# A change to a kernel

A Trainium2 kernel in raw Bass. Each change is traced through the code before it is run; then its result is given, and at the end why.

## The inputs

From the reference program:

~~~python
D_MODEL = 1024
BATCH = 1
SEQ = 512
DEPTH = 1
N_META = 16
BLOCK = 128
PAD = BLOCK - N_META
HEAD_DIM = 64
N_HEADS_A = 8
N_KV_A = 2
GROUP_A = N_HEADS_A // N_KV_A
WINDOW = 128
N_HEADS_B = 8
T5_BUCKETS = 32
T5_MAX_DIST = 128
PEER_HEADS = 8
PEER_NKEYS = 128
PEER_EXPERTS = PEER_NKEYS * PEER_NKEYS
PEER_DQ = 256
PEER_TOPK = 16
PEER_CHUNK = 128
LN_EPS = 1e-5
NEG = -1e30
DEEPNORM_ALPHA = (2 * DEPTH) ** 0.25
DEEPNORM_BETA = (8 * DEPTH) ** -0.25
FORGET_BIAS = 3.0
W_QA = N_HEADS_A * HEAD_DIM
W_KA = N_KV_A * HEAD_DIM
W_B = N_HEADS_B * HEAD_DIM
IN_SIZES = (W_QA, W_KA, W_KA, W_B, W_B, W_B, N_HEADS_B, D_MODEL, D_MODEL)
IN_VALUE_COLS = (False, False, True, False, False, True, False, False, False)
IN_COLS = W_QA + 2 * W_KA + 3 * W_B + N_HEADS_B + 2 * D_MODEL
kernel_name = 'hybrid_swa_fox_peer_block'
_drawn_inputs = setup_inputs
def setup_inputs(seed: int = 0) -> dict:
    key = jax.random.key(seed)
    ks = jax.random.split(key, 24)
    f32 = jnp.float32
    D = D_MODEL
    beta = DEEPNORM_BETA
    nrm = lambda k, shape, s: jax.random.normal(k, shape, f32) * s
    x = nrm(ks[0], (BATCH, SEQ, D), 1.0)
    meta_tokens = nrm(ks[1], (N_META, D), 1.0)
    emb_ln_g = 1.0 + nrm(ks[2], (D,), 0.02)
    emb_ln_b = nrm(ks[3], (D,), 0.02)
    rel_bias = nrm(ks[4], (T5_BUCKETS, N_HEADS_A), 0.5)
    in_keys = jax.random.split(ks[5], len(IN_SIZES))
    w_in = jnp.concatenate(
        [nrm(kk, (DEPTH, D, n), D ** -0.5 * (beta if isv else 1.0))
         for kk, n, isv in zip(in_keys, IN_SIZES, IN_VALUE_COLS)], axis=-1)
    b_in = nrm(ks[6], (DEPTH, IN_COLS), 0.02)
    f0 = W_QA + 2 * W_KA + 3 * W_B
    b_in = b_in.at[:, f0:f0 + N_HEADS_B].add(FORGET_BIAS)
    attn_sinks = nrm(ks[7], (DEPTH, N_HEADS_A), 0.5)
    w_pa = nrm(ks[8], (DEPTH, W_QA, D), W_QA ** -0.5 * beta)
    w_pb = nrm(ks[9], (DEPTH, W_B, D), W_B ** -0.5 * beta)
    w_o = nrm(ks[10], (DEPTH, D, D), D ** -0.5 * beta)
    ln1_g = 1.0 + nrm(ks[11], (DEPTH, D), 0.02)
    ln1_b = nrm(ks[12], (DEPTH, D), 0.02)
    peer_wq = nrm(ks[13], (DEPTH, D, PEER_HEADS * PEER_DQ), D ** -0.5)
    peer_subkeys = nrm(ks[14], (DEPTH, PEER_HEADS, 2, PEER_NKEYS, PEER_DQ // 2), (PEER_DQ // 2) ** -0.5)
    peer_u = nrm(ks[15], (DEPTH, PEER_EXPERTS, D), D ** -0.5 * beta)
    peer_v = nrm(ks[16], (DEPTH, PEER_EXPERTS, D), beta)
    ln2_g = 1.0 + nrm(ks[17], (DEPTH, D), 0.02)
    ln2_b = nrm(ks[18], (DEPTH, D), 0.02)
    return {'x': x, 'meta_tokens': meta_tokens, 'emb_ln_g': emb_ln_g, 'emb_ln_b': emb_ln_b,
            'rel_bias': rel_bias, 'w_in': w_in, 'b_in': b_in, 'attn_sinks': attn_sinks,
            'w_pa': w_pa, 'w_pb': w_pb, 'w_o': w_o, 'ln1_g': ln1_g, 'ln1_b': ln1_b,
            'peer_wq': peer_wq, 'peer_subkeys': peer_subkeys, 'peer_u': peer_u, 'peer_v': peer_v,
            'ln2_g': ln2_g, 'ln2_b': ln2_b}
def setup_inputs(seed=0):
    import zlib
    import numpy as np
    out = dict(_drawn_inputs(seed))
    spreads = {}
    factors = {'meta_tokens': 21.143,
     'rel_bias': 3.852,
     'attn_sinks': 64.0,
     'ln2_g': 8.243,
     'ln2_b': 8.334}
    for name, (base, spread) in spreads.items():
        noise = np.random.default_rng([zlib.crc32(name.encode()), seed]).standard_normal(out[name].shape)
        drawn = base * np.exp(spread * noise) if base else spread * noise
        out[name] = __import__('jax').numpy.asarray(drawn.astype(out[name].dtype))
    for name, factor in factors.items():
        out[name] = (out[name] * factor).astype(out[name].dtype)
    return out
~~~

## The kernel

This version passes the check below. Parts that the changes do not touch are left out, as marked.

~~~python
from contextlib import ExitStack
import numpy as np
import concourse.bass as bass
from concourse import mybir
P = 128
D = 1024
SEQ = 512
META = 16
COLS = SEQ + META
HALF = COLS // 2
KT = D // P
NBLK = SEQ // P
HEADS = 8
HD = 64
NKEYS = 128
TOPK = 16
BUCKETS = 32
EPS = 1e-5
ALPHA = 2.0 ** 0.25
NEG = -1e30
LOWEST = -3.0e38
GATE_SCALE = 2.0 ** 15
RING = 4
N_PROJ = 18
B_GATE = N_PROJ + 1
QUAD = 32
N_EARLY = 3
N_MERGE = 24
N_OUT = 8
N_PQ = 16
FIRST_MERGE = N_PROJ
N_GATE = 2 * KT - 1
SIDE_GATES = N_GATE - 2
FIRST_MIX = FIRST_MERGE + 2 * KT
FIRST_OUT = FIRST_MERGE + N_MERGE
FIRST_PQ = FIRST_OUT + N_OUT
FIRST_U = FIRST_PQ + N_PQ
FIRST_V = FIRST_U + NKEYS
UNITS = 2 * NBLK * HEADS
EXTRA = 16
PARTS = P // EXTRA
DENSE = SEQ - P - EXTRA
LAST = FIRST_V + NKEYS
PADDED = 64
CHUNK = 8
BATCHES = DENSE // CHUNK
STORED = 16
STORES = DENSE // STORED
STORE_PARTS = 4
VGROUP = 8
GATE_PARTS = 4
PART = -(-23 // GATE_PARTS)
GATHERS = 7
SLOTS = HEADS * TOPK
MORE = SLOTS // PARTS
COLUMNS = SLOTS + MORE
NEAR, FAR_COLS = 4, 4
CANDS = NEAR * TOPK + (TOPK - NEAR) * FAR_COLS
DECODE = [4, 16, 48, 84]
TURN = [None, 21, 57, 93]
BATCH_AT = [23 + 2 * b for b in range(16)] + [59 + 2 * b for b in range(16)] + [95 + b for b in range(14)]
LOW_BY_ACT = 32
GATE_AT = [at + (3 if b < LOW_BY_ACT else 2) for b, at in enumerate(BATCH_AT)]
SEARCHES = sorted([(FIRST_PQ + 4 + 2 * h, FIRST_PQ + 5 + 2 * h, 0, h) for h in range(HEADS)] +
# ... lines 65 to 67 left out
UNIT_FIRST = [first for first, _, _, _ in SEARCHES]
UNIT_SECOND = [second for _, second, _, _ in SEARCHES]
DOT, AXPY = 0, 1
HALF_SLOTS = SLOTS // 2
ITEMS = ([(DOT, j) for j in range(HALF_SLOTS)] +
# ... lines 73 to 77 left out
DOTS_DONE = [max(i + 1 for i, it in enumerate(ITEMS) if it == (DOT, j)) for j in range(COLUMNS)]
COEF = 16
FIRST_ROWS = 0
# ... lines 81 to 87 left out
    for at in DECODE:
# ... lines 89 to 91 left out
    for at in BATCH_AT:
# ... lines 93 to 96 left out
    for at in TURN[1:]:
# ... lines 98 to 111 left out
AHEAD = 3
ITEMS_AT = [0]
# ... lines 114 to 119 left out
ALU = mybir.AluOpType
ACT = mybir.ActivationFunctionType
AX = mybir.AxisListType
C_ID, C_MASK, C_IOTA, C_IOTA16, C_EPS, C_ONE, C_SUM = 0, 128, 256, 384, 400, 401, 402
C_COLS = 402 + EXTRA
class Chain:
    def __init__(self, eng, sem):
        self.eng, self.sem, self.n, self.past = eng, sem, 0, 0
    def mark(self, ins):
        ins.then_inc(self.sem, 1)
        self.n += 1
    def settle(self):
        self.eng.wait_ge(self.sem, self.n + self.past)
    def settle_apart(self, memset, spare):
        self.settle()
        memset(spare, 0.0)
    def link(self, ins):
        self.mark(ins)
        self.settle()
    def loop(self, i, each):
        self.start, self.each, self.past = self.n, each, i * each
    def end(self, times):
        assert self.n - self.start == self.each, (self.n - self.start, self.each)
        self.n = self.start + self.each * times
        self.past = 0
def unit_of(u):
    window = u < UNITS // 2
    n, h = (u % (UNITS // 2)) // HEADS, u % HEADS
    tile, half = (h // 4 * 2 + h % 2, h // 2 % 2) if window else (h // 2, h % 2)
    return window, n, h, tile, half
def pieces_of(u):
    window, n, _, _, _ = unit_of(u)
    if window:
        return [(0, META, None), (META, P, 0)] if n == 0 else [(0, P, n - 1), (P, P, n)]
    return [(0, META, None)] + [(META + P * b, P, b) for b in range(n + 1)]
def width_of(u):
    c, k, _ = pieces_of(u)[-1]
    return c + k
PAIRED = UNITS // 2
STEPS = [(u, u + 1) for u in range(0, PAIRED, 2)] + [(u,) for u in range(PAIRED, UNITS)]
N_STEPS = len(STEPS)
def placed(s):
    return [(u, i * width_of(u)) for i, u in enumerate(STEPS[s])]
def pieces_at(s):
    return [(u, first + c, keys, b) for u, first in placed(s) for c, keys, b in pieces_of(u)]
def has_meta(s):
    return sum(b is None for _, _, _, b in pieces_at(s))
TILES = [3] * 24 + [2] * 8 + [3, 3, 3, 3, 2, 2, 1, 2] + [2, 2, 1, 0, 2, 2, 2, 2]
def tiles_before(s):
    return sum(TILES[:s])
def slab_ended(s):
    done, before = tiles_before(s + 1) // KT, tiles_before(s) // KT
    return done - 1 if 0 <= s < N_STEPS and done > before else None
def paired_step(s):
    return s >= NBLK
def meta_slot(s, i):
    return (s // 2 % 2, s % 2) if paired_step(s) else (s % 2, i)
def block_ended(s):
    return STEPS[s][-1] // HEADS if 0 <= s < N_STEPS and STEPS[s][-1] % HEADS == HEADS - 1 else None
def build(nc, x, meta, consts, buckets, outside, norm_cols, b_cols, rel_bias, sinks, w_forget, w_proj, w_merge, w_out,
          w_pq, subkeys, u_exp, v_exp, u_rows, norm_rows, out):
    ctx = ExitStack()
    with ctx:
        def sem(name):
            return ctx.enter_context(nc.semaphore(name))
        def place(stack, **specs):
            return [stack.enter_context(nc.sbuf_tensor(n, s, t)) for n, (s, t) in specs.items()]
# ... lines 187 to 202 left out
        acc, = place(ctx, acc=([P, KT, SEQ], F32))
# ... lines 204 to 217 left out
                                              sexp=([P, UNITS], F32), snk=([P, 2, HEADS], F32))
                with ExitStack() as v:
                    relb, buck, wrow = place(v, relb=([BUCKETS, HEADS], F32), buck=([BUCKETS, 3 * P], F32),
                                             wrow=([HEADS, 2, 3 * P], F32))
                early_gates, = place(t, early_gates=([P, N_GATE // 2, SEQ], F32))
            gate, mix = place(s, gate=([P, 2, 2, SEQ], F32), mix=([P, 2, 2, SEQ], F32))
            m_hi, m_lo = place(s, m_hi=([P, KT, SEQ], F32R), m_lo=([P, KT, SEQ], F32R))
            r_tok, = place(s, r_tok=([P, NBLK, D], F32))
        with ExitStack() as s:
            stats1, mv1, rs1 = place(s, stats1=([P, NBLK, 30], F32), mv1=([P, NBLK, 2], F32), rs1=([P, 5, NBLK], F32))
        with ExitStack() as s:
            h_row, y_row = place(s, h_row=([P, D], F32), y_row=([P, D], F32))
            y_more, = place(s, y_more=([P, D], F32))
            dots, coef, idx, g_row = place(s, dots=([P, COLUMNS], F32), coef=([P, COLUMNS], F32),
                                           idx=([P, COLUMNS], U32), g_row=([P, COLUMNS], F32))
            idx_last, = place(s, idx_last=([P, SLOTS], U32))
            keys, best, gsum = place(s, keys=([P, 2, SLOTS], F32), best=([P, 2, SLOTS], F32), gsum=([P, 3, HEADS], F32))
            iabT, gT_hi, gT_lo, iota_h = place(s, iabT=([P, P // CHUNK, 2, CHUNK], F16), gT_hi=([P, P], F16),
                                                   gT_lo=([P, P], F32), iota_h=([P, NKEYS, 2], F16))
# ... lines 237 to 265 left out
        eq = y_more[:, :].bitcast(F16).rearrange("p (h j i) -> p h j i", h=HEADS, i=TOPK)
        psS = ctx.enter_context(nc.psum_tensor("psS", [P, 2, 2 * SEQ], F32))
        psT = ctx.enter_context(nc.psum_tensor("psT", [P, 2 * SEQ], F32))
        psO = ctx.enter_context(nc.psum_tensor("psO", [P, 2, SEQ], F32))
        banks = [psS[:, 0, 0:SEQ], psS[:, 0, SEQ:], psS[:, 1, 0:SEQ], psS[:, 1, SEQ:],
                 psT[:, 0:SEQ], psT[:, SEQ:], psO[:, 0, :], psO[:, 1, :]]
        def out_bank(m):
            return (m + 4) % KT
        def sum_cols(k, t, count=1):
            if k >= KT - 2:
                return banks[0 if k == KT - 2 else 2][:, t * P:(t + 1) * P]
            at = (t % 2 * 2 + k % 2) * P
            return banks[((4, 5), (6, 7), (1, 3))[k // 2][t // 2]][:, at:at + count * P]
        def unit_bank(k):
            return banks[(4, 5, 7)[k % 3]]
        wide = [psS[:, 0, :], psS[:, 1, :], psT[:, :], psO[:, :, :].rearrange("p o q -> p (o q)")]
        w_dram = nc.dram_tensor("w_dram", [P, HEADS, 3 * P], F32).ap()
        c_dram = nc.dram_tensor("c_dram", [HEADS, COLS], F32).ap()
        sc_dram = nc.dram_tensor("sc_dram", [NBLK, P, 2 * HEADS * NKEYS], F32).ap()
        gelu_dram = nc.dram_tensor("gelu_dram", [NKEYS, P, DENSE], F32).ap()
        gates_dram = nc.dram_tensor("gates_dram", [NKEYS // VGROUP, P, STORES, VGROUP * STORED], F32).ap()
        idx_dram = nc.dram_tensor("idx_dram", [EXTRA, SLOTS], U32).ap()
        g_dram = nc.dram_tensor("g_dram", [EXTRA, SLOTS], F32).ap()
# ... lines 289 to 291 left out
        hi_done, lo_done, slab_used = sem("hi_done"), sem("lo_done"), sem("slab_used")
# ... lines 293 to 298 left out
            sem("z_done"), sem("soft_done"), sem("c_done"), sem("c_out"), sem("ck_in"), sem("c_turned"))
        w_mm, w_done, w_stored, biasA_in = sem("w_mm"), sem("w_done"), sem("w_stored"), sem("biasA_in")
        v_turned, v_ready = sem("v_turned"), sem("v_ready")
        s_mm, nmax_done, exp_done, p_done, p_turned, pT_done, pM_done = (
            sem("s_mm"), sem("nmax_done"), sem("exp_done"), sem("p_done"), sem("p_turned"), sem("pT_done"), sem("pM_done"))
        pv_mm, o_hi_done, o_lo_done = sem("pv_mm"), sem("o_hi_done"), sem("o_lo_done")
        gate_in_done = sem("gate_in_done")
        gate_done, mix_done, m_hi_done, m_lo_done = sem("gate_done"), sem("mix_done"), sem("m_hi_done"), sem("m_lo_done")
        x_half = sem("x_half")
        r_done, h_done = sem("r_done"), sem("h_done")
        r_turned, r_stats_done, var1_done, std1_done = sem("r_turned"), sem("r_stats_done"), sem("var1_done"), sem("std1_done")
        rs1_done, unit_dve, unit_act, unit_turned = (
            sem("rs1_done"), sem("unit_dve"), sem("unit_act"), sem("unit_turned"))
        sk_hi_done, sk_done, pq_hi_done, pq_lo_done, sc_mm, sc_done = (
            sem("sk_hi_done"), sem("sk_done"), sem("pq_hi_done"), sem("pq_lo_done"), sem("sc_mm"), sem("sc_done"))
        gelu_done, now_used, decoded = sem("gelu_done"), sem("now_used"), sem("decoded")
        sc_out, now_in = [sem(f"sc_out{r}") for r in range(2)], [sem(f"now_in{r}") for r in range(2)]
        gelu_out = [sem(f"gelu_out{r}") for r in range(RING)]
        less_done, g_exp_done, g_done, idx_turned, gT_hi_done, idx_done = (
# ... lines 318 to 333 left out
        def staging(q):
            return (q + STORES) % 2
        stores_of = [sum(staging(q) == r for q in range(STORES)) for r in range(2)]
        def slab_source(n):
            if n < FIRST_MERGE:
                return w_proj[n]
            if n < FIRST_OUT:
                return w_merge[n - FIRST_MERGE]
            if n < FIRST_PQ:
                return w_out[n - FIRST_OUT]
            if n < FIRST_U:
                return w_pq[n - FIRST_PQ]
            if n < FIRST_V:
                return u_exp[n - FIRST_U]
            return v_exp[n - FIRST_V]
        def load(sp, n):
            if n >= RING:
                sp.wait_ge(lo_done, n - RING + 1)
            sp.dma_start(raw[:, n % RING, :], slab_source(n)).then_inc(landed[n % RING], 16)
        def split_hi(act, n):
            act.wait_ge(landed[n % RING], 16 * (n // RING + 1))
            if n >= RING:
                act.wait_ge(slab_used, n - RING + 1)
            nc.scalar.activation(hi[:, n % RING, :], raw[:, n % RING, :], ACT.Copy).then_inc(hi_done, 1)
        def split_lo(dve, n):
            dve.wait_ge(hi_done, n + 1)
            nc.vector.tensor_tensor(lo[:, n % RING, :], raw[:, n % RING, :], hi[:, n % RING, :].bitcast(F32),
                                    ALU.subtract).then_inc(lo_done, 1)
        def pq_bank(q):
            return banks[(1, 3, 6, 7)[q]] if q < 4 else banks[2 * (q % 2)]
        def split_product(out_ap, w_h, w_l, x_h, x_l, start, stop):
            nc.tensor.matmul(out_ap, w_h, x_l, start=start, stop=False)
            nc.tensor.matmul(out_ap, w_l, x_h, start=False, stop=False)
            return nc.tensor.matmul(out_ap, w_h, x_h, start=False, stop=stop)
        def slab_parts(slot, k):
            return hi[:, slot, k * P:(k + 1) * P], lo[:, slot, k * P:(k + 1) * P]
        def gate_bank(v):
            return psS[:, v % 2, SEQ:] if v < SIDE_GATES else psO[:, N_GATE - 1 - v, :]
        def gate_input(v):
            half = N_GATE // 2
            return early_gates[:, v, :] if v < half else late_gates[:, v - half, :]
        def exp_count(s):
            return sum(2 if unit_of(u)[0] else 1 for step in STEPS[:s + 1] for u in step)
        def meta_count(s):
            return sum(has_meta(t) > 0 for t in range(s + 1))
        @block.sync
        def _(sp):
# ... lines 381 to 393 left out
            for n in range(RING, LAST):
# ... lines 395 to 417 left out
                if 0 <= v < NKEYS:
# ... lines 419 to 421 left out
                    sp.dma_start(gel_in[:, v % RING, :], gelu_dram[v]).then_inc(gel_in_s[v % RING], 16)
            sp.wait_ge(slab_used, FIRST_V)
            sp.dma_start(gain_shift[:, :, :].rearrange("p r d -> p (r d)"),
                         norm_rows.rearrange("r d -> (r d)").partition_broadcast(P)).then_inc(rows_in, 16)
# ... lines 426 to 428 left out
            for c in range(2):
                cols = slice(c * D // 2, (c + 1) * D // 2)
                sp.wait_ge(tok_done, NBLK + c)
                sp.dma_start(out[(NBLK - 1) * P:, cols], tok[:, NBLK - 1, cols]).then_inc(out_sent, 16)
            sp.wait_ge(out_sent, 16 * (NBLK + 1))
        @block.gpsimd
        def _(pool):
            pool.wait_ge(w_done, 1)
            pool.dma_start(w_dram.rearrange("q h m -> h q m"),
                           wrow[:, 0, :].unsqueeze(1).to_broadcast([HEADS, P, 3 * P])).then_inc(w_stored, 16)
            pool.wait_ge(w_stored, 16)
            skewed = bass.AP(w_dram.tensor, P - 1, [[3 * P * HEADS - 1, P], [3 * P, HEADS], [1, 2 * P]])
            pool.dma_start(biasA[:, :, :], skewed).then_inc(biasA_in, 16)
            pool.wait_ge(c_done, 1)
            pool.dma_start(c_dram[:, 0:META], logf[:, 5, SEQ:COLS]).then_inc(c_out, 16)
            pool.dma_start(c_dram[:, META:COLS], logf[:, 5, 0:SEQ]).then_inc(c_out, 16)
            pool.wait_ge(c_out, 32)
            pool.wait_ge(xT_done, KT)
            pool.dma_start(ckB[:, :, :].rearrange("p h c -> p (h c)"),
                           c_dram.rearrange("h c -> (h c)").partition_broadcast(P)).then_inc(ck_in, 16)
            pool.wait_ge(r_done, N_OUT)
            pool.dma_start(sk_raw[:, :, :], subkeys).then_inc(keys_in, 16)
            for q in range(N_PQ):
                pool.wait_ge(sc_done, q + 1)
                pool.dma_start(sc_dram[:, :, q * NKEYS:(q + 1) * NKEYS].rearrange("t p k -> p t k"),
                               sc[:, q % 2, :].rearrange("p (t k) -> p t k", t=NBLK)).then_inc(sc_out[q % 2], 16)
            pool.wait_ge(idx_done, 1)
            for i, (kind, j) in enumerate(ITEMS):
                if i >= GATHERS:
                    pool.wait_ge(item_done, i - GATHERS + 1)
                if (kind, j) == (DOT, SLOTS):
                    pool.wait_ge(more_idx_in, 16)
                nc.gpsimd.indirect_dma_start(
                    out=gat[:, i % GATHERS, :], out_offset=None, in_=u_rows if kind == DOT else v_rows,
                    in_offset=bass.IndirectOffsetOnAxis(idx[:, j:j + 1], 0)).then_inc(gat_in[i % GATHERS], 16)
            pool.wait_ge(rest_inv, 1)
            rest_rs, t1, var = rs2[:, 3, 1:NBLK], rs2[:, 2, 1:NBLK], rs2[:, 4, 1:NBLK]
            pool_own = Chain(pool, pool_step)
# ... lines 467 to 472 left out
        def _(act):
# ... lines 474 to 511 left out
            for b in range(NBLK + 1):
                act.wait_ge(v_turned, b + 1)
                if b < NBLK:
                    nc.scalar.activation(vN[:, b, :], psS[:, b % 2, 0:640], ACT.Copy).then_inc(v_ready, 1)
                else:
                    nc.scalar.activation(vM[:, :], psT[0:META, 0:640], ACT.Copy).then_inc(v_ready, 1)
            def gate_inputs(v):
                act.wait_ge(slab_used, FIRST_MERGE + v + 1)
                tile = B_GATE + 8 * (v % 2) + v // 2
                nc.scalar.activation(gate_input(v), gate_bank(v), ACT.Identity,
                                     bias=bcol[:, tile:tile + 1]).then_inc(gate_in_done, 1)
            for s in range(N_STEPS + 4):
# ... lines 524 to 538 left out
                if 1 <= s <= N_STEPS:
# ... lines 540 to 542 left out
                    cols = P * sum(b is not None for _, _, _, b in pieces_at(s - 1))
                    nc.scalar.activation(pT[:, (s - 1) % 3, 0:cols], psT[:, 0:cols], ACT.Copy).then_inc(pT_done, 1)
                    if has_meta(s - 1):
                        metas = has_meta(s - 1)
# ... lines 547 to 562 left out
            for m in range(KT):
# ... lines 564 to 566 left out
                for j in range(2):
                    if 2 * m + j < N_GATE:
                        nc.scalar.activation(gate[:, m % 2, j, :], gate_input(2 * m + j), ACT.Sigmoid).then_inc(gate_done, 1)
                    else:
                        act.wait_ge(slab_used, FIRST_MERGE + N_GATE + 1)
                        nc.scalar.activation(gate[:, m % 2, j, :], psS[:, 1, j * SEQ:(j + 1) * SEQ], ACT.Sigmoid,
                                             bias=bcol[:, B_GATE + 8 * j + m:B_GATE + 8 * j + m + 1]).then_inc(gate_done, 1)
                act.wait_ge(mix_done, m + 1)
                nc.scalar.activation(m_hi[:, m, :], mix[:, m % 2, 0, :], ACT.Copy).then_inc(m_hi_done, 1)
            for m in range(N_OUT):
                split_hi(act, FIRST_OUT + m + AHEAD)
            act.wait_ge(var1_done, 1)
            nc.scalar.activation(rs1[:, 0, :], mv1[:, :, 1], ACT.Sqrt, bias=eps).then_inc(std1_done, 1)
            act.wait_ge(rs1_done, 1)
            for k in (0, 4):
# ... lines 582 to 609 left out
            def gate_exp(t):
                act.wait_ge(less_done, t + 1)
                nc.scalar.activation(best[:, t % 2, :], best[:, t % 2, :], ACT.Exp).then_inc(g_exp_done, 1)
            def rows_of_first_block():
                act.wait_ge(row_turned, 1)
                nc.scalar.activation(h_row[:, :], wide[2], ACT.Copy)
                nc.scalar.activation(h_more, wide[3].rearrange("p (k d) -> p k d", k=KT), ACT.Copy)
                nc.scalar.activation(y_row[:, :], wide[2], ACT.Copy, scale=ALPHA).then_inc(row_done, 1)
            def evacuate_batch(b):
                act.wait_ge(G_mm, b + 1)
                chunk, part = b // (STORED // CHUNK), b % (STORED // CHUNK)
                if part == 0 and chunk >= 2:
                    act.wait_ge(gates_out[staging(chunk)], 16 * STORE_PARTS * (chunk // 2))
                nc.scalar.activation(gates[:, staging(chunk), :, part * CHUNK:(part + 1) * CHUNK],
                                     wide[2 + b % 2].rearrange("p (c b) -> p b c", c=CHUNK), ACT.Copy,
                                     scale=1.0 / GATE_SCALE).then_inc(G_act, 1)
            def store_part(i):
                q, part = i // STORE_PARTS, i % STORE_PARTS
                act.wait_ge(G_act, (q + 1) * (STORED // CHUNK))
                r, share = staging(q), NKEYS // VGROUP // STORE_PARTS
                groups = slice(part * share, (part + 1) * share)
                act.dma_start(gates_dram[groups, :, q, :].rearrange("g a k -> a g k"),
                              gates[:, r, groups.start * VGROUP:groups.stop * VGROUP, :].rearrange(
                                  "a (g b) t -> a g (b t)", b=VGROUP)).then_inc(gates_out[r], 16)
            def hot_low_parts(b):
                r, at = b % 2, b * CHUNK % P
                act.wait_ge(hotAB_done, b + 1)
                for c in range(CHUNK):
                    last = nc.scalar.activation(hotG_lo[:, r, c // 2, :, c % 2], hotAB[:, r, CHUNK // 2 + c // 2, :, c % 2],
                                                ACT.Copy,
                                                scale=gT_lo[:, at + c:at + c + 1])
                last.then_inc(hot_lo_done, 1)
            def store_last_block():
                act.wait_ge(g_done, NBLK - 1)
                act.dma_start(idx_dram, idx_last[P - EXTRA:P, :]).then_inc(more_out, 16)
                act.dma_start(g_dram, best[P - EXTRA:P, (NBLK - 1) % 2, :]).then_inc(more_out, 16)
            def load_more():
                act.wait_ge(more_out, 32)
                act.dma_start(idx[:, SLOTS:COLUMNS], idx_dram.rearrange("t (s c) -> (t s) c", s=PARTS)).then_inc(
                    more_idx_in, 16)
                act.dma_start(g_row[:, SLOTS:COLUMNS], g_dram.rearrange("t (s c) -> (t s) c", s=PARTS)).then_inc(
                    more_g_in, 16)
            def gelu_of_dots(c):
                act.wait_ge(item_done, DOTS_DONE[COEF * (c + 1) - 1])
                cols = slice(COEF * c, COEF * (c + 1))
                nc.scalar.activation(coef[:, cols], dots[:, cols], ACT.Gelu).then_inc(coef_done, 1)
            def norm_of_row_std(cols):
                nc.scalar.activation(rs2[:, 0, cols], mv2[:, cols, 1], ACT.Sqrt, bias=eps).then_inc(std2_done, 1)
# ... lines 658 to 709 left out
        def _(dve):
            own = Chain(dve, dve_step)
            V = nc.vector
            def newton(y, var, t1):
                own.link(V.tensor_tensor(t1, y, y, ALU.mult))
                own.link(V.scalar_tensor_tensor(t1, var, EPS, t1, ALU.add, ALU.mult))
                own.link(V.tensor_scalar(t1, t1, -0.5, 1.5, ALU.mult, ALU.add))
                own.link(V.tensor_tensor(y, y, t1, ALU.mult))
# ... lines 718 to 756 left out
            for n in range(N_PROJ):
                c = n + 1
                if n >= 1:
                    split_lo(dve, n + AHEAD)
                dve.wait_ge(slab_used, n + 1)
                bias = bcol[:, c:c + 1]
                def halves(v):
                    return v.rearrange("p (b c) -> p b c", b=2)
# ... lines 765 to 798 left out
            for s in range(N_STEPS + 5):
# ... lines 800 to 802 left out
                def sum_done():
                    if last_step:
                        dve.wait_ge(exp_done, exp_count(s - 1))
                        if unit_of(u0)[0]:
                            r0 = rsum[:, 0, u0:u1]
                            own.mark(V.tensor_tensor(r0, r0, sexp[:, u0:u1], ALU.add))
                def invert_sum():
                    if last_step:
                        own.mark(V.reciprocal(rsum[:, 1, u0:u1], rsum[:, 0, u0:u1]))
                if s < N_STEPS:
                    u, count = STEPS[s][0], len(STEPS[s])
                    window, n, h, tile, half = unit_of(u)
                    L = width_of(u)
                    S = psS[:, s % 2, 0:count * L].rearrange("p (g k) -> p g k", g=count)
# ... lines 817 to 826 left out
                    else:
# ... lines 828 to 835 left out
                        own.settle()
                        V.tensor_reduce(nmax[:, u:u + count], S, AX.X, ALU.max, negate=True).then_inc(nmax_done, 1)
                else:
                    sum_done()
# ... lines 840 to 851 left out
                if w is not None:
                    dve.wait_ge(o_hi_done, w + 1)
                    cols = slice((w % NBLK) * P, (w % NBLK + 1) * P)
                    V.tensor_tensor(oT_lo[:, w // NBLK, :, cols], psO[:, w % 2, :].rearrange("p (t q) -> p t q", t=4),
                                    oT_hi[:, w // NBLK, :, cols].bitcast(F32), ALU.subtract).then_inc(o_lo_done, 1)
            split_lo(dve, FIRST_MERGE + N_GATE + AHEAD)
            for m in range(KT):
                split_lo(dve, FIRST_MIX + m + AHEAD)
                dve.wait_ge(slab_used, FIRST_MIX + m + 1)
                dve.wait_ge(gate_done, 2 * m + 2)
                if m >= 2:
# ... lines 863 to 868 left out
                V.tensor_tensor(m_lo[:, m, :], mix[:, m % 2, 0, :], m_hi[:, m, :].bitcast(F32),
                                ALU.subtract).then_inc(m_lo_done, 1)
            def quarter_stats(c):
                dve.wait_ge(r_turned, c + 1)
                for t in range(NBLK):
                    ins = V.bn_stats(stats1[:, t, 6 * c:6 * c + 6], sum_cols(2 * c, t, 2) if c < 3 else
                                     sum_cols(KT - 5 + c, t))
                    if t < NBLK - 1:
                        own.mark(ins)
                ins.then_inc(r_stats_done, 1)
            for m in range(KT):
                split_lo(dve, FIRST_OUT + m + AHEAD)
                own.link(V.tensor_tensor(acc[:, m, :], hT_hi[:, m, 0:SEQ].bitcast(F32), hT_lo[:, m, 0:SEQ].bitcast(F32),
                                         ALU.add))
                if m >= 3 and m % 2 == 1:
                    quarter_stats((m - 3) // 2)
                dve.wait_ge(slab_used, FIRST_OUT + m + 1)
                V.scalar_tensor_tensor(acc[:, m, :], acc[:, m, :], ALPHA, psS[:, m % 2, 0:SEQ],
                                       ALU.mult, ALU.add).then_inc(r_done, 1)
            quarter_stats(3)
            quarter_stats(4)
            dve.wait_ge(r_stats_done, 5)
            for t in range(NBLK):
                own.mark(V.bn_aggr(mv1[:, t, :], stats1[:, t, :]))
            own.settle()
            V.tensor_copy(rs1[:, 1, :], mv1[:, :, 1]).then_inc(var1_done, 1)
            dve.wait_ge(var1_done, 1)
            dve.wait_ge(std1_done, 1)
            own.link(V.reciprocal(rs1[:, 3, :], rs1[:, 0, :]))
            newton(rs1[:, 3, :], rs1[:, 1, :], rs1[:, 2, :])
            V.scalar_tensor_tensor(rs1[:, 4, :], mv1[:, :, 0], -1.0, rs1[:, 3, :], ALU.mult, ALU.mult).then_inc(rs1_done, 1)
            def unit_piece(k, t, count):
                V.tensor_scalar(r_tok[:, t, k * P:(k + count) * P], sum_cols(k, t, count), mv1[:, t, 0:1],
                                rs1[:, 3, t:t + 1], ALU.subtract, ALU.mult).then_inc(unit_dve, 1)
            for k, some in ((0, (0, 1)), (2, (0, 1, 2, 3)), (4, (0, 1))):
                for t in some:
# ... lines 905 to 961 left out
            def heads_of(v):
                return v.rearrange("p (u k) -> p u k", k=TOPK)
# ... lines 964 to 1021 left out
            def turned_keys(t):
                dve.wait_ge(idx_turned, t)
                if t > 1:
                    dve.wait_ge(hot_lo_done, (t - 1) * (P // CHUNK))
                own.mark(V.tensor_copy(iabT[:, :, 0, :], banks[4][:, 0:P].rearrange("p (b c) -> p b c", c=CHUNK)))
                own.mark(V.tensor_copy(iabT[:, :, 1, :], banks[4][:, P:2 * P].rearrange("p (b c) -> p b c", c=CHUNK)))
                dve.wait_ge(gT_hi_done, t)
                own.mark(V.scalar_tensor_tensor(gT_lo[:, :], banks[5][:, 0:P], GATE_SCALE, gT_hi[:, :],
                                                ALU.mult, ALU.subtract))
                own.settle()
# ... lines 1032 to 1036 left out
                def spread(v):
                    return v.rearrange("p (q c) -> p q c", c=2).unsqueeze(2).to_broadcast([P, v.shape[1] // 2, NKEYS, 2])
# ... lines 1039 to 1048 left out
            def weights_of_dots(c):
                dve.wait_ge(coef_done, c + 1)
                if COEF * c == SLOTS:
                    dve.wait_ge(more_g_in, 16)
                cols = slice(COEF * c, COEF * (c + 1))
                own.mark(V.tensor_tensor(coef[:, cols], coef[:, cols], g_row[:, cols], ALU.mult))
# ... lines 1055 to 1076 left out
            def at_position(n):
                for k in range(NBLK * HEADS):
                    if UNIT_FIRST[k] == n:
                        top_first(k)
                    if UNIT_SECOND[k] == n:
                        top_second(k)
# ... lines 1083 to 1140 left out
            def row_stats(t, source, c):
                own.mark(V.bn_stats(stats2[:, t, 6 * c:6 * c + 6], source[:, c * 512:(c + 1) * 512]))
            def row_moments(t):
                own.mark(V.bn_aggr(mv2[:, t, :], stats2[:, t, :]))
            def row_var(cols):
                own.settle()
                V.tensor_copy(rs2[:, 1, cols], mv2[:, cols, 1]).then_inc(var2_done, 1)
            def row_gain(t, source):
                own.mark(V.scalar_tensor_tensor(tok[:, t, :], source, mv2[:, t, 0:1], gain_shift[:, 0, :],
                                                ALU.subtract, ALU.mult))
            def row_rs(cols, count):
                dve.wait_ge(var2_done, count)
                dve.wait_ge(std2_done, count)
                own.link(V.reciprocal(rs2[:, 3, cols], rs2[:, 0, cols]))
                newton(rs2[:, 3, cols], rs2[:, 1, cols], rs2[:, 2, cols])
            def row_shift(t, cols=slice(0, D)):
                V.scalar_tensor_tensor(tok[:, t, cols], tok[:, t, cols], rs2[:, 3, t:t + 1], gain_shift[:, 1, cols],
                                       ALU.mult, ALU.add).then_inc(tok_done, 1)
# ... lines 1159 to 1168 left out
            def result_stats(c):
                dve.wait_ge(out_turned, c + 1)
                for t in range(1, NBLK):
                    row_stats(t, wide[(t + 1) % NBLK], c)
# ... lines 1173 to 1196 left out
        def _(pe):
            mm, turn = nc.tensor.matmul, nc.tensor.transpose
            def slab(n, slot, out_ap, x_h, x_l, ks, ends=(True, True)):
                for a, (k, kx) in enumerate(ks):
                    wh, wl = slab_parts(slot, k)
                    last = split_product(out_ap, wh, wl, x_h(kx), x_l(kx), ends[0] and a == 0,
                                         ends[1] and a == len(ks) - 1)
                return last
            def tokens(k):
                return hT_hi[:, k, 0:SEQ]
            def tokens_lo(k):
                return hT_lo[:, k, 0:SEQ]
# ... lines 1209 to 1275 left out
            def key_runs(u):
                runs = []
                for c, width, b in pieces_of(u):
                    k = 0 if b is None else META + b * P
                    if runs and runs[-1][2] == k:
                        runs[-1] = (*runs[-1][:2], k + width)
                    else:
                        runs.append((c, k, k + width))
                c, k0, k1 = runs[-1]
                if c + k1 - k0 > SEQ:
                    runs[-1:] = [(c, k0, k0 + SEQ - c), (SEQ, k0 + SEQ - c, k1)]
                return runs
            def gate_tile(done):
                v, k = done // KT, done % KT
                if k == 0:
                    pe.wait_ge(lo_done, FIRST_MERGE + v + 1)
                    if v >= 2:
                        pe.wait_ge(gate_in_done, v - 1)
# ... lines 1294 to 1298 left out
                if k == KT - 1:
                    last.then_inc(slab_used, 1)
            def value_places(s):
                blocks = sum(b is not None for _, _, b in pieces_of(STEPS[s][0]))
                return [(u, s, i * P * blocks, i) for i, u in enumerate(STEPS[s])]
# ... lines 1304 to 1325 left out
            for s in range(-1, N_STEPS + 2):
# ... lines 1327 to 1361 left out
                if s == N_STEPS:
                    n = FIRST_MERGE + N_GATE
                    pe.wait_ge(lo_done, n + 1)
                    slab(n, n % RING, psS[:, 1, SEQ:], tokens, tokens_lo, all_k[:2], ends=(True, False))
                if s >= 2:
# ... lines 1367 to 1374 left out
            n = FIRST_MERGE + N_GATE
            slab(n, n % RING, psS[:, 1, SEQ:], tokens, tokens_lo, all_k[2:], ends=(False, True)).then_inc(slab_used, 1)
            pe.wait_ge(o_lo_done, 2 * NBLK)
            for m in range(KT):
                n = FIRST_MIX + m
                pe.wait_ge(lo_done, n + 1)
                if m == 1:
                    pe.wait_ge(gate_in_done, N_GATE)
                if m >= 2:
                    pe.wait_ge(mix_done, m - 1)
                for e in range(2):
                    last = slab(n, n % RING, banks[4 + 2 * (m % 2) + e], lambda k: oT_hi[:, e, k, :],
                                lambda k: oT_lo[:, e, k, :], [(4 * e + k, k) for k in range(4)])
                last.then_inc(slab_used, 1)
            def turn_sum(k):
                pe.wait_ge(r_done, k + 1)
                for t in range(NBLK):
                    last = turn(sum_cols(k, t), acc[:, k, t * P:(t + 1) * P], ident)
                if k % 2 == 1 or k == KT - 2:
                    last.then_inc(r_turned, 1)
            pe.wait_ge(gate_done, 2 * KT)
            for m in range(N_OUT):
                n = FIRST_OUT + m
                pe.wait_ge(lo_done, n + 1)
                if m >= 2:
                    pe.wait_ge(r_done, m - 1)
                for k in range(KT):
                    if m == 0:
                        pe.wait_ge(m_lo_done, k + 1)
                    last = slab(n, n % RING, psS[:, m % 2, 0:SEQ], lambda k: m_hi[:, k, :], lambda k: m_lo[:, k, :],
                                [(k, k)], ends=(k == 0, k == KT - 1))
                last.then_inc(slab_used, 1)
                if m >= 1:
                    turn_sum(m - 1)
            turn_sum(KT - 1)
            def turn_unit(k):
                pe.wait_ge(unit_dve, (2, 2, 6, 6, 8, 8, 12, 16)[k])
                pe.wait_ge(unit_act, 4 if k >= 4 else 2)
                if k >= 3:
                    pe.wait_ge(h_done, k - 2)
                for t in range(NBLK):
                    last = turn(unit_bank(k)[:, t * P:(t + 1) * P], r_tok[:, t, k * P:(k + 1) * P], ident)
                last.then_inc(unit_turned, 1)
            for k in range(3):
# ... lines 1419 to 1421 left out
            for q in range(3):
                pe.wait_ge(lo_done, FIRST_PQ + q + 1)
            for k in range(KT):
                pe.wait_ge(hT_lo_done, KT + k + 1)
                for q in range(3):
                    n = FIRST_PQ + q
                    last = slab(n, n % RING, pq_bank(q), tokens, tokens_lo, [(k, k)], ends=(k == 0, k == KT - 1))
                    if k == KT - 1:
                        last.then_inc(slab_used, 1)
                if k + 3 < KT:
                    turn_unit(k + 3)
            for q in range(3, N_PQ + 1):
                if q < N_PQ:
                    n = FIRST_PQ + q
                    pe.wait_ge(lo_done, n + 1)
                    if q >= 4:
                        pe.wait_ge(pq_lo_done, q - 1 if q >= 6 else q - 3)
                    slab(n, n % RING, pq_bank(q), tokens, tokens_lo, all_k).then_inc(slab_used, 1)
                for c in ((0, 1) if q == 3 else (2, 3) if q == 4 else (q - 1,)):
                    pe.wait_ge(sk_done, 1)
# ... lines 1442 to 1448 left out
                    last.then_inc(sc_mm, 1)
            def dense(k):
                return hT_hi[:, k, P:P + DENSE]
            def dense_lo(k):
                return hT_lo[:, k, P:P + DENSE]
            def gate_matrices(b):
                r = b % 2
                pe.wait_ge(hot_done, b + 1)
                pe.wait_ge(hot_lo_done, b + 1)
                if b >= 2:
                    pe.wait_ge(G_act, b - 1)
                for c in range(CHUNK):
                    dst = banks[4 + 2 * r + c // 4][:, (c % 4) * P:(c % 4 + 1) * P]
                    q, s = c // 2, c % 2
                    mm(dst, hotAB[:, r, q, :, s], hotG_hi[:, r, q, :, s], start=True, stop=False)
                    last = mm(dst, hotAB[:, r, q, :, s], hotG_lo[:, r, q, :, s], start=False, stop=True)
                last.then_inc(G_mm, 1)
            def turn_keys(t):
                pe.wait_ge(g_done, t)
                pe.wait_ge(row_done, 1)
                if t > 1:
                    pe.wait_ge(G_act, (t - 1) * (P // CHUNK))
                turn(banks[4][:, 0:P], keys[:, 0, :], ident)
                turn(banks[4][:, P:2 * P], keys[:, 1, :], ident)
                turn(banks[5][:, 0:P], best[:, t % 2, :], ident).then_inc(idx_turned, 1)
            batch = 0
            for s in range(NKEYS):
                n = FIRST_U + s
                pe.wait_ge(lo_done, n + 1)
                if s >= RING:
                    pe.wait_ge(gelu_done, s - RING + 1)
                slab(n, n % RING, banks[s % RING][:, 0:DENSE], dense, dense_lo, all_k).then_inc(slab_used, 1)
                if s == FIRST_ROWS:
                    pe.wait_ge(sc_done, N_PQ)
                    for k in range(KT):
                        turn(wide[2][:, k * P:(k + 1) * P], acc[:, k, 0:P], ident)
                    for k in range(KT):
                        if k == 0:
                            pe.wait_ge(repeated, 1)
                        last = mm(wide[3][:, k * P:(k + 1) * P], y_more[:, k * P:(k + 1) * P], ident, start=True, stop=True)
                    last.then_inc(row_turned, 1)
                if s in TURN:
                    turn_keys(TURN.index(s))
                if s in GATE_AT:
                    gate_matrices(batch)
                    batch += 1
            def expert_values(v, m):
                bank, n = out_bank(m), FIRST_V + v
                if v == 0:
                    if bank >= RING:
                        pe.wait_ge(G_act, BATCHES)
                    else:
                        pe.wait_ge(gelu_done, NKEYS - RING + bank + 1)
                wh, wl = slab_parts(n % RING, m)
                return split_product(banks[bank][:, 0:DENSE], wh, wl, act_hi[:, v % RING, :], act_lo[:, v % RING, :],
                                     v == 0, v == NKEYS - 1)
            def turn_result(k):
                pe.wait_ge(y_added, max(k + 1, 5 if k < KT // 2 else 6))
                for t in range(1, NBLK):
                    last = turn(wide[(t + 1) % NBLK][:, k * P:(k + 1) * P], acc[:, k, t * P:(t + 1) * P], ident)
                return last
            for v in range(NKEYS - 2):
                pe.wait_ge(lo_done, FIRST_V + v + 1)
                pe.wait_ge(alo_done, v + 1)
                for m in range(KT):
                    last = expert_values(v, m)
                last.then_inc(slab_used, 1)
            pe.wait_ge(lo_done, LAST)
            pe.wait_ge(alo_done, NKEYS)
            for m in range(KT):
# ... lines 1519 to 1531 left out
def constants():
# ... lines 1533 to 1548 left out
    return c, hot, outside
def tiles(w):
    k, f = w.shape
    return w.reshape(k // P, P, f // P, P).transpose(2, 1, 0, 3)
def kernel(x, meta_tokens, emb_ln_g, emb_ln_b, rel_bias, w_in, b_in, attn_sinks, w_pa, w_pb, w_o,
# ... lines 1554 to 1570 left out
    both = np.stack([tiles(win[:, ga:ga + D]), tiles(win[:, gb:gb + D]),
                     np.concatenate([tiles(a["w_pa"][0].reshape(HEADS, HD, D)[order].reshape(512, D)),
                                     tiles(a["w_pb"][0])], axis=2)], axis=1)
# ... lines 1574 to 1592 left out
    for name, v in ins.items():
        v = np.ascontiguousarray(v)
        arrays[f"in_{name}"] = v
        args.append(nc.dram_tensor(f"in_{name}", v.shape, mybir.dt.from_np(v.dtype), kind="ExternalInput").ap())
    out = nc.dram_tensor("out_0", (SEQ, D), F32, kind="ExternalOutput").ap()
# ... lines 1598 to 1601 left out
~~~

## The check

Each version is built for the chip and then run in the instruction-level simulator with its race detector on. The run must end, and the outputs must be finite and agree with the reference within bounds. A version can fail by a data race, a semaphore race, a deadlock, NaN or inf, wrong values, a read of memory that it has not written, or a refusal by the build. The simulator fills memory that was never written with NaN and refuses most reads of bytes that still belong to an earlier tile.

## Change 1, to the kernel above

~~~diff
--- before.py
+++ after.py
@@ -49,6 +49,7 @@
 STORE_PARTS = 4
 VGROUP = 8
 GATE_PARTS = 4
+HALF_SEQ = 256
 PART = -(-23 // GATE_PARTS)
 GATHERS = 7
 SLOTS = HEADS * TOPK
@@ -224,7 +225,7 @@
             m_hi, m_lo = place(s, m_hi=([P, KT, SEQ], F32R), m_lo=([P, KT, SEQ], F32R))
             r_tok, = place(s, r_tok=([P, NBLK, D], F32))
         with ExitStack() as s:
-            stats1, mv1, rs1 = place(s, stats1=([P, NBLK, 30], F32), mv1=([P, NBLK, 2], F32), rs1=([P, 5, NBLK], F32))
+            stats1, mv1, rs1 = place(s, stats1=([P, NBLK, 24], F32), mv1=([P, NBLK, 2], F32), rs1=([P, 5, NBLK], F32))
         with ExitStack() as s:
             h_row, y_row = place(s, h_row=([P, D], F32), y_row=([P, D], F32))
             y_more, = place(s, y_more=([P, D], F32))
@@ -272,10 +273,8 @@
         def out_bank(m):
             return (m + 4) % KT
         def sum_cols(k, t, count=1):
-            if k >= KT - 2:
-                return banks[0 if k == KT - 2 else 2][:, t * P:(t + 1) * P]
             at = (t % 2 * 2 + k % 2) * P
-            return banks[((4, 5), (6, 7), (1, 3))[k // 2][t // 2]][:, at:at + count * P]
+            return banks[((4, 5), (6, 7), (1, 3), (2, 0))[k // 2][t // 2]][:, at:at + count * P]
         def unit_bank(k):
             return banks[(4, 5, 7)[k % 3]]
         wide = [psS[:, 0, :], psS[:, 1, :], psT[:, :], psO[:, :, :].rearrange("p o q -> p (o q)")]
@@ -305,6 +304,7 @@
         gate_in_done = sem("gate_in_done")
         gate_done, mix_done, m_hi_done, m_lo_done = sem("gate_done"), sem("mix_done"), sem("m_hi_done"), sem("m_lo_done")
         x_half = sem("x_half")
+        out_half = sem("out_half")
         r_done, h_done = sem("r_done"), sem("h_done")
         r_turned, r_stats_done, var1_done, std1_done = sem("r_turned"), sem("r_stats_done"), sem("var1_done"), sem("std1_done")
         rs1_done, unit_dve, unit_act, unit_turned = (
@@ -446,7 +446,7 @@
             pool.wait_ge(xT_done, KT)
             pool.dma_start(ckB[:, :, :].rearrange("p h c -> p (h c)"),
                            c_dram.rearrange("h c -> (h c)").partition_broadcast(P)).then_inc(ck_in, 16)
-            pool.wait_ge(r_done, N_OUT)
+            pool.wait_ge(r_done, N_OUT + 1)
             pool.dma_start(sk_raw[:, :, :], subkeys).then_inc(keys_in, 16)
             for q in range(N_PQ):
                 pool.wait_ge(sc_done, q + 1)
@@ -876,20 +876,34 @@
                     if t < NBLK - 1:
                         own.mark(ins)
                 ins.then_inc(r_stats_done, 1)
+            def last_stats(tiles):
+                for t in tiles:
+                    own.mark(V.bn_stats(stats1[:, t, 18:24], sum_cols(KT - 2, t, 2)))
+                own.settle()
+                for t in tiles:
+                    own.mark(V.bn_aggr(mv1[:, t, :], stats1[:, t, :]))
             for m in range(KT):
                 split_lo(dve, FIRST_OUT + m + AHEAD)
                 own.link(V.tensor_tensor(acc[:, m, :], hT_hi[:, m, 0:SEQ].bitcast(F32), hT_lo[:, m, 0:SEQ].bitcast(F32),
                                          ALU.add))
                 if m >= 3 and m % 2 == 1:
                     quarter_stats((m - 3) // 2)
+                if m == KT - 1:
+                    break
                 dve.wait_ge(slab_used, FIRST_OUT + m + 1)
                 V.scalar_tensor_tensor(acc[:, m, :], acc[:, m, :], ALPHA, psS[:, m % 2, 0:SEQ],
                                        ALU.mult, ALU.add).then_inc(r_done, 1)
-            quarter_stats(3)
-            quarter_stats(4)
-            dve.wait_ge(r_stats_done, 5)
-            for t in range(NBLK):
-                own.mark(V.bn_aggr(mv1[:, t, :], stats1[:, t, :]))
+            dve.wait_ge(out_half, 1)
+            V.scalar_tensor_tensor(acc[:, KT - 1, 0:HALF_SEQ], acc[:, KT - 1, 0:HALF_SEQ], ALPHA, banks[2][:, 0:HALF_SEQ],
+                                   ALU.mult, ALU.add).then_inc(r_done, 1)
+            dve.wait_ge(r_stats_done, 3)
+            dve.wait_ge(r_turned, 4)
+            last_stats((0, 1))
+            dve.wait_ge(slab_used, FIRST_OUT + KT)
+            V.scalar_tensor_tensor(acc[:, KT - 1, HALF_SEQ:], acc[:, KT - 1, HALF_SEQ:], ALPHA, banks[0][:, 0:HALF_SEQ],
+                                   ALU.mult, ALU.add).then_inc(r_done, 1)
+            dve.wait_ge(r_turned, 5)
+            last_stats((2, 3))
             own.settle()
             V.tensor_copy(rs1[:, 1, :], mv1[:, :, 1]).then_inc(var1_done, 1)
             dve.wait_ge(var1_done, 1)
@@ -1386,14 +1400,14 @@
                     last = slab(n, n % RING, banks[4 + 2 * (m % 2) + e], lambda k: oT_hi[:, e, k, :],
                                 lambda k: oT_lo[:, e, k, :], [(4 * e + k, k) for k in range(4)])
                 last.then_inc(slab_used, 1)
-            def turn_sum(k):
-                pe.wait_ge(r_done, k + 1)
-                for t in range(NBLK):
+            def turn_sum(k, tiles=range(NBLK), more=0):
+                pe.wait_ge(r_done, k + 1 + more)
+                for t in tiles:
                     last = turn(sum_cols(k, t), acc[:, k, t * P:(t + 1) * P], ident)
-                if k % 2 == 1 or k == KT - 2:
+                if k % 2 == 1:
                     last.then_inc(r_turned, 1)
             pe.wait_ge(gate_done, 2 * KT)
-            for m in range(N_OUT):
+            for m in range(N_OUT - 1):
                 n = FIRST_OUT + m
                 pe.wait_ge(lo_done, n + 1)
                 if m >= 2:
@@ -1406,7 +1420,24 @@
                 last.then_inc(slab_used, 1)
                 if m >= 1:
                     turn_sum(m - 1)
-            turn_sum(KT - 1)
+            n = FIRST_OUT + KT - 1
+            pe.wait_ge(lo_done, n + 1)
+            pe.wait_ge(r_done, KT - 2)
+            for half in range(2):
+                cols = slice(half * HALF_SEQ, (half + 1) * HALF_SEQ)
+                if half == 1:
+                    pe.wait_ge(r_done, KT - 1)
+                for k in range(KT):
+                    if half == 1 and k == KT // 2:
+                        pe.wait_ge(r_done, KT)
+                        turn_sum(KT - 2, (0, 1))
+                        turn_sum(KT - 1, (0, 1))
+                    last = slab(n, n % RING, banks[0 if half else 2][:, 0:HALF_SEQ], lambda k: m_hi[:, k, cols], lambda k: m_lo[:, k, cols],
+                                [(k, k)], ends=(k == 0, k == KT - 1))
+                last.then_inc(slab_used if half else out_half, 1)
+            pe.wait_ge(r_done, KT + 1)
+            turn_sum(KT - 2, (2, 3))
+            turn_sum(KT - 1, (2, 3), 1)
             def turn_unit(k):
                 pe.wait_ge(unit_dve, (2, 2, 6, 6, 8, 8, 12, 16)[k])
                 pe.wait_ge(unit_act, 4 if k >= 4 else 2)
@@ -1477,7 +1508,12 @@
                 pe.wait_ge(lo_done, n + 1)
                 if s >= RING:
                     pe.wait_ge(gelu_done, s - RING + 1)
-                slab(n, n % RING, banks[s % RING][:, 0:DENSE], dense, dense_lo, all_k).then_inc(slab_used, 1)
+                for ks in (all_k[:KT // 2], all_k[KT // 2:]):
+                    last = slab(n, n % RING, banks[s % RING][:, 0:DENSE], dense, dense_lo, ks,
+                                ends=(ks[0][0] == 0, ks[-1][0] == KT - 1))
+                    if s - 1 in TURN and ks[0][0] == 0:
+                        turn_keys(TURN.index(s - 1))
+                last.then_inc(slab_used, 1)
                 if s == FIRST_ROWS:
                     pe.wait_ge(sc_done, N_PQ)
                     for k in range(KT):
@@ -1487,8 +1523,6 @@
                             pe.wait_ge(repeated, 1)
                         last = mm(wide[3][:, k * P:(k + 1) * P], y_more[:, k * P:(k + 1) * P], ident, start=True, stop=True)
                     last.then_inc(row_turned, 1)
-                if s in TURN:
-                    turn_keys(TURN.index(s))
                 if s in GATE_AT:
                     gate_matrices(batch)
                     batch += 1
~~~

### Trace

1. The diff, hunk by hunk.
- `HALF_SEQ = 256`: new constant.
- `stats1` shrinks from 30 to 24 columns.
- `sum_cols`: k = 6, 7 now map to banks (2, 0) by `t // 2`, offset `(t % 2 * 2 + k % 2) * P`.
- New semaphore `out_half`.
- Pool: the `sk_raw` load waits `r_done` >= 9.
- DVE: the last residual update is split into two halves reading `banks[2]` and `banks[0]`; `last_stats` replaces `quarter_stats(3)`, `quarter_stats(4)` and the aggregate loop; waits on `out_half`, `r_stats_done`, `r_turned`, `slab_used`.
- PE: `turn_sum` takes tiles and no longer increments at k = 6; the out loop runs m = 0..6; the last slab is done in two token halves, into bank 2, then bank 0, with turns inserted.
- PE expert loop: each slab is split in two, and `turn_keys` moves to the middle of slab s+1.

2. Layout. `banks[0]` = `psS[:, 0, 0:512]`, `banks[2]` = `psS[:, 1, 0:512]`. The out slab m writes bank 0 for even m, bank 2 for odd m. New `sum_cols`:
- (6,0): bank 2, 0:128; (7,0): bank 2, 128:256
- (6,1): bank 2, 256:384; (7,1): bank 2, 384:512
- tiles 2, 3: the same columns in bank 0.
`sum_cols(6, t, 2)` spans 256 columns holding k = 6 then k = 7, so one `bn_stats` per tile covers both. `stats1` columns 0:18 come from quarters 0..2, 18:24 from `last_stats`; 24 columns, all written, every group of 256 elements. Printed callers use (k, count) pairs through the same function.

3. Semaphore counts. `r_done`: DVE m = 0..6 give 1..7, the first half gives 8, the second 9. `r_turned`: loop turns k = 0..5 increment at 1, 3, 5 (values 1..3); `turn_sum(7, (0, 1))` gives 4, `turn_sum(7, (2, 3), 1)` gives 5; k = 6 gives none. The total stays 5. `slab_used`: m = 0..6 reach `FIRST_OUT + 7`, half 1 reaches `FIRST_OUT + 8` = `FIRST_OUT + KT`, as before. `r_stats_done` ends at 3, matched by `dve.wait_ge(r_stats_done, 3)`. Each has a single incrementing engine. Pool's wait for 9 is reachable. Whether left-out lines wait on `r_done` 8 or `r_stats_done` 5 is not printed.

4. Half 0 into bank 2. Is bank 2 free? Its last reader is DVE m = 5, which raises `r_done` to 6; `pe.wait_ge(r_done, KT - 2)` waits for 6. Closed. The DVE read of `banks[2][:, 0:256]` follows `dve.wait_ge(out_half, 1)`, raised on the last matmul of half 0.

5. Half 1 into bank 0. Its last reader is DVE m = 6 (`r_done` 7); `pe.wait_ge(r_done, KT - 1)` covers it. At k = 4, PE waits `r_done` >= 8, so the DVE has finished reading bank 2 and writing `acc[:, 7, 0:256]`; the four turns then overwrite bank 2, reading `acc[:, 6, 0:256]` (done at 7) and `acc[:, 7, 0:256]`. Do the turns break the open group in bank 0? The Trainium skill, "PSUM — Partial Sum Buffer", states that a `first_mm` clears bits only in the bank that holds the output; that is bank 2, so the bank 0 sum keeps accumulating.

6. Deadlock test. DVE at m = 7: `split_lo(FIRST_OUT + 10)` needs `hi_done`, whose `split_hi` waits `slab_used` >= `FIRST_OUT + 7`, given by m = 6. `quarter_stats(2)` needs `r_turned` 3, from `turn_sum(5)` after m = 6. PE half 0 needs `lo_done` `FIRST_OUT + 8`, produced at DVE m = 4. Then out_half, r_done 8, r_turned 4, slab_used, r_done 9, r_turned 5 alternate between the engines without a cycle.

7. Bank concurrency in the tail. `last_stats((0, 1))` reads bank 2 after `r_turned` 4, while PE writes bank 0 only. PE's next turns wait `r_done` 9 and write bank 0; the DVE read of bank 0 is the instruction that raises 9. `last_stats((2, 3))` waits `r_turned` 5, attached to the last turn. Do the k = 6 turns without an increment complete first? The Trainium skill, "TensorE: Matmul & The Clock Gate", says matmuls end in program order and transposes are matmuls, so the increment on the k = 7 turn covers them. No two engines meet in one bank.

8. Same-engine DVE order. `bn_aggr` reads `stats1[:, t, 0:24]`: the quarter stats of t < 3 are marked on `own`, t = 3 increments `r_stats_done`; `own.settle()` inside `last_stats` and the wait for 3 cover both. `acc[:, 7, :]` is written by the linked add before both half updates, which touch disjoint columns. The second `last_stats` writes `stats1[:, 2:4, 18:24]`, disjoint from the aggregates of tiles 0, 1. The final `own.settle()` precedes the copy from `mv1`. `own` counts are kept by the Chain, so they follow the new marks.

9. Later readers of the sums. `unit_piece` and the ACT pieces read `sum_cols` after `rs1_done`, which follows `r_turned` 5. Does PE overwrite banks 0 or 2 early? `pq_bank(q)` uses 1, 3, 6, 7 for q < 4, and 0 or 2 from q = 4; `turn_unit(7)` waits `unit_dve` 16 earlier in PE order. `unit_bank` uses 4, 5, 7. The rest of the DVE unit loop and the ACT loop are left out; the same two banks hold k = 6, 7 as before, only regrouped. Could DVE and ACT now share a bank there? `turn_unit` waits for k = 6, 7 are `unit_dve` 12 and 16 with `unit_act` staying at 4, so eight single DVE pieces serve k = 6, 7, and ACT's loop runs only over k in (0, 4). Count 1 gives a valid slice.

10. Moved `turn_keys`. For s − 1 in {21, 57, 93}, it runs at s = 22, 58, 94 after the first four k. `None` never equals s − 1. The open group is in `banks[s % 4]` = 2, 2, 2; the turns write banks 4 and 5, outside it. `ends` is (True, False) then (False, True), and `slab_used` rises once per slab. Does a `gate_matrices` call change sides? Before, the turn at s = 21 came ahead of any gate at 21; now gates at s − 1 precede the turn. `GATE_AT`: 26..56 even, 62..92 even, then b ≥ 32 gives 97..110. None equals 21, 57, 93, so the PE order among turns and gate batches is unchanged, and the waits `g_done`, `row_done`, `G_act` travel with the function.

11. Deadlock from the delay? The turn now needs `lo_done` for slab s and `gelu_done` s − 3 first, and `slab_used` for slab s waits behind `g_done`. `BATCH_AT` starts at 23, 59, 95, two positions after `TURN`. `split_lo` runs `AHEAD` = 3 slabs early, so slab 22's low part exists before the DVE waits `idx_turned`. The positions of `turned_keys`, the ACT `gT_hi` step and `gate_exp` are left out; no printed line forms a cycle.

12. Weighing. No fault appears in the printed lines: counts match, banks are separated, values are regrouped consistently. The riskiest new access is the turn into bank 2 in the middle of the bank 0 group, closed by `pe.wait_ge(r_done, KT)`; next is the moved `turn_keys`, whose partners are unprinted. The forecast is a pass, with a residual chance of a hang or race in left-out scheduling.

Verdict before the run: it passes the check (chance of passing: 77 in 100).

### Result

The version passed the check.

## Why change 1 passed

A near version failed with a data race:

~~~text
PsumBankConflict: PSUM bank conflict (core 0): DVE READ(psS) and the earlier PE WRITE(psS) both use PSUM bank 2, partitions 0-31, and nothing orders them: the earlier instruction is PE instruction #2011 and engine DVE is only synchronized with PE instructions through #1990.
Prior Instruction I-13233 :  PE Matmult out=[dt.float32@psS_set+1280:[[2048, 128], [1, 256]]] in=[dt.float32r@m_hi_set+2816:[[4096, 128], [1, 256]], dt.float32r@lo_set+1664:[[4096, 128], [1, 128]]] start_tensor_calc=False stop_tensor_calc=False tile_size=(128, 128) tile_position=(0, 0) 
[cut]
~~~

From that version to this one (the hunks that bear on the fault; 3 others are left out):

~~~diff
--- before.py
+++ after.py
@@ -274,8 +274,6 @@
             return (m + 4) % KT
         def sum_cols(k, t, count=1):
-            if k >= KT - 2:
-                return banks[0 if k == KT - 2 else 2][:, t * P:(t + 1) * P]
             at = (t % 2 * 2 + k % 2) * P
-            return banks[((4, 5), (6, 7), (1, 3))[k // 2][t // 2]][:, at:at + count * P]
+            return banks[((4, 5), (6, 7), (1, 3), (2, 0))[k // 2][t // 2]][:, at:at + count * P]
         def unit_bank(k):
             return banks[(4, 5, 7)[k % 3]]
@@ -897,14 +895,13 @@
                                        ALU.mult, ALU.add).then_inc(r_done, 1)
             dve.wait_ge(out_half, 1)
-            V.scalar_tensor_tensor(acc[:, KT - 1, 0:HALF_SEQ], acc[:, KT - 1, 0:HALF_SEQ], ALPHA, psS[:, 1, 0:HALF_SEQ],
+            V.scalar_tensor_tensor(acc[:, KT - 1, 0:HALF_SEQ], acc[:, KT - 1, 0:HALF_SEQ], ALPHA, banks[2][:, 0:HALF_SEQ],
                                    ALU.mult, ALU.add).then_inc(r_done, 1)
-            quarter_stats(3)
-            dve.wait_ge(r_stats_done, 4)
-            dve.wait_ge(r_turned, 5)
+            dve.wait_ge(r_stats_done, 3)
+            dve.wait_ge(r_turned, 4)
             last_stats((0, 1))
             dve.wait_ge(slab_used, FIRST_OUT + KT)
-            V.scalar_tensor_tensor(acc[:, KT - 1, HALF_SEQ:], acc[:, KT - 1, HALF_SEQ:], ALPHA, psS[:, 1, HALF_SEQ:SEQ],
+            V.scalar_tensor_tensor(acc[:, KT - 1, HALF_SEQ:], acc[:, KT - 1, HALF_SEQ:], ALPHA, banks[0][:, 0:HALF_SEQ],
                                    ALU.mult, ALU.add).then_inc(r_done, 1)
-            dve.wait_ge(r_turned, 6)
+            dve.wait_ge(r_turned, 5)
             last_stats((2, 3))
             own.settle()
@@ -1429,12 +1426,16 @@
             for half in range(2):
                 cols = slice(half * HALF_SEQ, (half + 1) * HALF_SEQ)
+                if half == 1:
+                    pe.wait_ge(r_done, KT - 1)
                 for k in range(KT):
-                    if half == 1 and k == 2:
-                        turn_sum(KT - 2)
-                    if half == 1 and k == KT - 2:
+                    if half == 1 and k == KT // 2:
+                        pe.wait_ge(r_done, KT)
+                        turn_sum(KT - 2, (0, 1))
                         turn_sum(KT - 1, (0, 1))
-                    last = slab(n, n % RING, psS[:, 1, cols], lambda k: m_hi[:, k, cols], lambda k: m_lo[:, k, cols],
+                    last = slab(n, n % RING, banks[0 if half else 2][:, 0:HALF_SEQ], lambda k: m_hi[:, k, cols], lambda k: m_lo[:, k, cols],
                                 [(k, k)], ends=(k == 0, k == KT - 1))
                 last.then_inc(slab_used if half else out_half, 1)
+            pe.wait_ge(r_done, KT + 1)
+            turn_sum(KT - 2, (2, 3))
             turn_sum(KT - 1, (2, 3), 1)
             def turn_unit(k):
~~~

The risk lay in splitting the last output slab into two token halves, so that the DVE reads the first half while PE computes the second. The near version wrote both halves to `psS[:, 1, cols]`, which is bank 2. After `dve.wait_ge(out_half, 1)` the DVE read `psS[:, 1, 0:HALF_SEQ]` while PE went on into columns 256:512 of that bank with no wait between them.

The message fits this: the matmul writes 256 columns at `psS_set+1280`, and `banks[2]` starts at 1024, so this is the second half. The message is cut before the DVE instruction, but the counts identify it. The inputs `m_hi_set+2816` and `lo_set+1664` make #2011 the second matmul of k = 5. Counting back 21 PE instructions (17 matmuls and the four turns of `turn_sum(KT - 2)`) gives #1990, the last matmul of the first half, which raises `out_half`. The DVE read that follows that wait alone is the first-half `scalar_tensor_tensor`.

The rule comes from the Trainium skill, "PSUM — Partial Sum Buffer": two engines on one bank and quadrant collide even at different addresses, so PSUM is guarded by bank.

This version sends the second half to another bank with `banks[0 if half else 2]`. `pe.wait_ge(r_done, KT - 1)` holds that write until the DVE has read slab 6 out of bank 0. The new `sum_cols` entry `(2, 0)` places tiles 0, 1 in bank 2 and tiles 2, 3 in bank 0, and each pair of `turn_sum` calls (four turns) waits for its bank's reader: `r_done` 8, then 9. The chip was not run.

The trace in hindsight. The forecast was right. Steps 4, 5 and 7 decided it: half 0 in bank 2, half 1 in bank 0, with waits on `r_done` 6, 7, 8 and 9 keeping PE and DVE apart. Step 9 inferred from the `unit_dve` waits 12 and 16 that the left-out DVE loop handles k = 6, 7 alone; steps 3 and 11 rested on left-out waits and on the unprinted positions of `turned_keys` and `gate_exp`. The pass settles those doubts for the simulator: no stale wait hangs, and the moved `turn_keys` forms no cycle.

To carry over. When a matmul output is split into halves so that another engine can read the first half early, check which PSUM bank each half lands in: disjoint columns of one bank still conflict. Where the two engines' accesses share a quadrant, each half needs its own bank or a wait, and every later write by another engine into that quadrant of either bank must wait for its last reader.
